# Transformer block with indexed top-k paged attention, gated convolution and MLP

A Trainium2 kernel in raw Bass, and a series of changes to it. Each change is traced through the code, then its result is given.

The kernel runs one transformer block over 1024 prompt tokens and 64 sample tokens, with one hand-written program per engine and semaphores as the only ordering between them. PE issues the projections as a list of units over six PSUM banks, and ACT and DVE empty those banks before they are reused. Index scores select 256 keys per query by a threshold search on DVE, attention then runs per head, and a convolution branch fills the other half of the mixed channels. The MLP runs in eight weight groups, with weights, activations and the normalised input each split into a high and a low part. SBUF is laid out by hand: `span` cuts views from `x_region` and `arena`, and `split` lays separate tensors over the same bytes for the MLP.

## The inputs

The reference program's inputs, by name, type and shape:

~~~text
x_prompt: float32 [1, 1024, 1024]
x_sample: float32 [8, 8, 1024]
cache_k: float32 [1, 320, 128, 8, 64]
cache_v: float32 [1, 320, 128, 8, 64]
cache_kidx: float32 [1, 320, 128, 32]
state_conv: float32 [1, 8, 2, 512]
page_table: int32 [8, 32]
rel_bias: float32 [32, 8]
g_mix: float32 [1, 1024]
w_in: float32 [1, 1024, 3368]
conv_w: float32 [1, 3, 512]
w_out: float32 [1, 1024, 1024]
g_mlp: float32 [1, 1024]
w_up: float32 [1, 1024, 4096]
w_down: float32 [1, 4096, 1024]
g_final: float32 [1024]
~~~

## The kernel

This version passes the check below. Parts that the changes do not touch are left out, as marked.

~~~python
from contextlib import ExitStack
import numpy as np
import concourse.bass as bass
from concourse import mybir
from concourse.alu_op_type import AluOpType as ALU
ACT = mybir.ActivationFunctionType
F32 = mybir.dt.float32
F32R = mybir.dt.float32r
I32 = mybir.dt.int32
BF16 = mybir.dt.bfloat16
U16 = mybir.dt.uint16
U8 = mybir.dt.uint8
AX = mybir.AxisListType.X
ds = bass.ds
P = 128
D = 1024
KT = D // P
SEQ = 1024
NB = SEQ // P
DB, DS = 8, 8
SMP = DB * DS
TOK = SEQ + SMP
PAST, PAGE = 4096, 128
NPG = PAST // PAGE
NPAIR = NPG // 2
H, HD = 8, 64
IH, ID = 8, 32
DA = H * HD
DC = D - DA
FF = 4 * D
TOPK = 256
NBUCK, MAXDIST = 32, 128
EPS = 1e-6
SCALE_Q = HD ** -0.5
SCALE_I = (ID ** -0.5) * (IH ** -0.5)
NEG = -1e30
LOW = -3.4028234663852886e38
TILES = [(t * P, min(P, TOK - t * P)) for t in range((TOK + P - 1) // P)]
NT = len(TILES)
CH = [(0, 384), (384, 384), (768, TOK - 768)]
CW = 384
C_Q, C_K, C_V, C_QI = 0, DA, 2 * DA, 3 * DA
C_KI = C_QI + IH * ID
C_BG = C_KI + ID + IH
C_CG, C_H = C_BG + DC, C_BG + 2 * DC
NIDX = ID + IH
DIN = C_H + DC
FIRST = TOPK // P
SEGW = [(i + 1) * P for i in range(FIRST, NB)]
NEWC = 2 * NPG * P // 4
SEGW.append(NEWC + SMP)
NSEG = len(SEGW)
SEGO = [sum(SEGW[:s]) for s in range(NSEG)]
SMPSEG = NSEG - 1
SCW = sum(SEGW)
TIEBITS = 13
R_GMIX, R_GMLP, R_GFIN, R_CW, R_ST = 0, KT, 2 * KT, 3 * KT, 3 * KT + 3 * (DC // P)
NROWS = R_ST + DB * 2 * (DC // P)
XW, LIMIT = KT * TOK, 52712
SBUF_BASE = 16512
K_ID, K_ONE, K_PAIR, K_M01, K_NF, K_CAUS, K_SQ = 0, 128, 256, 384, 448, 512, 768
KW = 776
def build_constants():
    import math
    r = np.arange(P)
    c = np.zeros((P, KW), np.float32)
    c[:, K_ID:K_ID + P] = np.eye(P)
    c[:, K_ONE:K_ONE + P] = 1.0
    c[:, K_PAIR:K_PAIR + P] = (r[:, None] % 64) == (r[None, :] % 64)
    q = np.arange(SMP)
    own = (q[:, None] // DS == q[None, :] // DS) & (q[None, :] <= q[:, None])
    c[:SMP, K_M01:K_M01 + SMP] = own
    c[:SMP, K_NF:K_NF + SMP] = np.where(own, 0.0, LOW)
    c[:, K_CAUS + P:K_CAUS + 2 * P] = np.where(r[None, :] <= r[:, None], 0.0, NEG)
    c[:SMP, K_SQ:K_SQ + DS] = (q[:, None] % DS) == np.arange(DS)[None, :]
    one = np.uint16(0x3F80)
    seld = np.zeros((P, DB, P), np.uint16)
    for b in range(DB):
        mine = (r[:, None] // 64 == r[None, :] // 64) & (r[:, None] % 64 // 8 == b) & (r[:, None] % 8 == r[None, :] % 8)
        seld[:, b, :] = mine * one
    own_head = ((q[:, None] // DS) == (np.arange(DA)[None, :] // HD)) * one
    def bucket(dist):
        n = np.maximum(dist, 0)
        half = NBUCK // 2
        nf = np.maximum(n, 1).astype(np.float32)
        large = half + (np.log(nf / np.float32(half)) / np.float32(math.log(MAXDIST / half))
                        * np.float32(NBUCK - half)).astype(np.int32)
        return np.where(n < half, n, np.minimum(large, NBUCK - 1))
    j = np.arange(3 * P - 1)
    ohp = (bucket(255 - j)[None, :] == np.arange(NBUCK)[:, None]).astype(np.float32)
    p = np.arange(P)
    pg2 = p // 64
    ohs = np.zeros((NBUCK, 3, DS, P), np.float32)
    for t in range(3):
        for i in range(DS):
            if t < 2:
                dist = PAST + i - ((NPG - 2 + pg2) * PAGE + (p % 64) * 2 + t)
            else:
                dist = i - (p % DS)
            ohs[:, t, i, :] = bucket(dist)[None, :] == np.arange(NBUCK)[:, None]
    col = np.arange(NEWC)
    cpair, ckg, cpg = col // 1024, (col % 1024) // 32, col % 32
    rank = np.zeros((P, NEWC + SMP), np.float32)
    key = (cpg * PAGE + ckg * 4 + cpair * 2)[None, :] + (r // 64)[:, None]
    rank[:, :NEWC] = PAST + DS - key
    rank[:64, NEWC:] = PAST + DS - (PAST + np.arange(SMP) % DS)[None, :]
    sel = np.zeros((P, DB, P), np.float32)
    for b in range(DB):
        sel[r, b, (r // 64) * 64 + b * 8 + r % 8] = 1.0
    ints = np.zeros((P, 64), np.int32)
    ints[:, :31] = 1 << (30 - np.arange(31))
    return {"c_main": c, "c_ohp": ohp, "c_ohs": ohs.reshape(NBUCK, -1), "c_rank": rank.astype(np.uint16),
            "c_sel": sel.reshape(P, -1), "c_seld": seld.reshape(P, -1), "c_bd": own_head.astype(np.uint16), "c_ints": ints,
            "c_tie": np.broadcast_to(2.0 ** (TIEBITS - 1 - np.arange(16, dtype=np.float32)), (P, 16)).copy()}
UNITS = []
# ... lines 116 to 131 left out
NFIRST = UPOS_K = next(u for u, x in enumerate(UNITS) if x[0] == "k")
UPOS = {(k, x): u for u, (k, x, _) in enumerate(UNITS)}
UCNT = []
# ... lines 135 to 138 left out
NPB = 6
LAST_OF_SLAB = {2: ("k", NT - 1), 3: ("q", (3, 2)), 4: ("bg", (0, 2)), 5: ("bg", (1, 2))}
VLAG = 10
LGN = NB * H
NSTEP = LGN + VLAG + 1
NTILE = DB * NPAIR
STEP_MAX = {H * (b + 1): b for b in range(DB)}
STEP_SUM = {H * (b + 1) + 2: b for b in range(DB)}
STEP_OUT = {H * (b + 1) + VLAG: b for b in range(DB)}
# ... lines 148 to 151 left out
STEP_ROW = {H * (i + 1) + 1: i for i in range(NB)}
STEP_TURN = {H * (i + 1) + 2: i for i in range(NB)}
def build(nc, a, outs):
    ctx = ExitStack()
    with ctx:
        def sem(name):
            return ctx.enter_context(nc.semaphore(name))
        def at(name, lo, n, dtype=F32):
            return nc.alloc_sbuf_tensor_at(name, [P, n], dtype, offset=SBUF_BASE + 4 * lo).ap()
        x_region = at("x_region", 0, XW)
        arena = at("arena", XW, LIMIT - XW)
        params = at("params", LIMIT, NROWS + CW)
        def span(lo, hi):
            assert hi <= XW or XW <= lo
            return x_region[:, lo:hi] if hi <= XW else arena[:, lo - XW:hi - XW]
        psum = ctx.enter_context(nc.psum_tensor("psum", [P, 8, 512], F32))
        btab = nc.dram_tensor("bias_scratch", [H, P, 383], F32).ap()
        wscr = nc.dram_tensor("wi_scratch", [SMP, IH], F32).ap()
        top = [0]
        def place(n, at=None):
            if at is None:
                at = top[0]
                top[0] += n
            return span(at, at + n), at
        def v3(ap, **k):
            return ap.rearrange("p (a b) -> p a b", **k)
        xT_, XAT = place(KT * TOK)
# ... lines 179 to 209 left out
        need = small[:, 40:40 + NSEG]
        ptb_, _ = place(DB * NPG)
        ptb = ptb_.bitcast(I32)
        mm = small[:, 48:50]
        gm = small[:, 50:51]
        nmx = small[:, 52:56]
        dst_, _ = place(32)
        rs8_, _ = place(16)
        rs8 = v3(rs8_, a=2)
        rinv8, _ = place(8)
        ulast_, _ = place(4 * 18)
        ulast = v3(ulast_, a=4)
        kT_, KTAT = place(4 * (TOK + 64))
        kT = v3(kT_, a=4)
        V_, VAT = place(NT * DA)
        V = v3(V_, a=NT)
        QIAT = top[0]
# ... lines 227 to 240 left out
        HR = (top[0] + 7) // 8 * 8 - 8 - 2 * CW
# ... lines 242 to 247 left out
        RQ_, _ = place(512, KTAT + 3072)
        RQ = RQ_.rearrange("p (q h r) -> p q h r", q=DS, h=H)
# ... lines 250 to 254 left out
        WB_, _ = place(1024, KTAT + 2048)
        WB = v3(WB_, a=DB)
        SEL_, _ = place(1024, KTAT + 3072)
        SEL = v3(SEL_, a=DB)
# ... lines 259 to 262 left out
        SC, SCAT = place(SCW, XAT)
# ... lines 264 to 267 left out
        RANK = span(QIAT, QIAT + 1056).bitcast(U16)
        TZ = span(QIAT + 1056, QIAT + 2112).bitcast(U16)
        cum = span(QIAT + 2112, QIAT + 2624).bitcast(U16)
        TM = span(QIAT, QIAT + 1056).bitcast(BF16)
        QB_, _ = place(2048, QIAT + 1056)
        QB = QB_.rearrange("p (b a c) -> p b a c", b=DB, a=4)
# ... lines 274 to 286 left out
        LW = NPAIR * P + SMP
        L_, LAT = place(2 * LW, XAT + SEGO[SMPSEG])
        L = v3(L_, a=2)
        own_head_u = span(LAT + 2 * LW, LAT + 2 * LW + DA // 2).bitcast(U16)
        own_head = span(LAT + 2 * LW, LAT + 2 * LW + DA // 2).bitcast(BF16)
        assert SEGO[SMPSEG] + 2 * LW + DA // 2 <= KT * TOK
        seld_u = span(KRAT + 512, KRAT + 1024).bitcast(U16)
        seld = v3(span(KRAT + 512, KRAT + 1024).bitcast(BF16), a=DB)
        PTd_, _ = place(2 * 384, SQAT)
        PTd = v3(PTd_, a=2)
        od, _ = place(DA, NTAT + 8192)
        dmax = v3(dst_[:, 0:18], a=2)
        dmx, dsw, dneg, dsum, drs = dst_[:, 18:19], dst_[:, 19:20], dst_[:, 20:22], dst_[:, 22:24], dst_[:, 24:26]
        xrow2 = [span(W0 + 1024 * t, W0 + 1024 * (t + 1)) for t in range(NT)]
        wout = v3(span(KTAT, KTAT + 8192), a=KT)
        def split(name, n, hi_at, lo_at, a):
            hi = at(name + "_hi", hi_at, n, F32R)
            lo = at(name + "_lo", lo_at, n, F32R)
            full = at(name + "_full", lo_at, n)
            return v3(hi, a=a), v3(lo, a=a), v3(full, a=a)
        HW_ = 4 * CW
        hrelu = v3(at("hrelu", HR, 2 * CW), a=2)
        MB = (KTAT + 7) // 8 * 8
        n_hi, n_lo, n_full = split("n", KT * TOK, MIXAT, NTAT, KT)
        wd_hi, wd_lo, wd_full = split("wdn", 4096, MB, MB + 4096, 4)
        h_hi, h_lo, h_full = split("h", 2 * HW_, MB + 8192, MB + 8192 + 2 * HW_, 2 * 4)
        wu_hi, wu_lo, wu_full = split("wup", 4096, MB + 12288 + 4 * HW_, MB + 8192 + 4 * HW_, KT)
        assert MB + 16384 + 4 * HW_ <= HR
        yrow = [span(MIXAT + 1024 * s, MIXAT + 1024 * (s + 1)) for s in range(2)]
        def bank(b):
            return psum[:, b, :]
        const_in, rows_in, ptab_in, pgidx_in = sem("const_in"), sem("rows_in"), sem("ptab_in"), sem("pgidx_in")
        rb_in, ohp_in, ohs_in, rows_turned = sem("rb_in"), sem("ohp_in"), sem("ohs_in"), sem("rows_turned")
        cols_ready, eps_set, x_turned, xt_dve = sem("cols_ready"), sem("eps_set"), sem("x_turned"), sem("xt_dve")
        xt_act, sq_ready, sq_used, root_ready = sem("xt_act"), sem("sq_ready"), sem("sq_used"), sem("root_ready")
# ... lines 322 to 338 left out
        kt_act, kt_dve, folded, l_done = sem("kt_act"), sem("kt_dve"), sem("folded"), sem("l_done")
        exp_done = sem("exp_done")
        wout_in, x2_turned, x2_dve, x2_act = sem("wout_in"), sem("x2_turned"), sem("x2_dve"), sem("x2_act")
        wup_in, wdn_in, wo_ready, wo_done = sem("wup_in"), sem("wdn_in"), sem("wo_ready"), sem("wo_done")
        up_ready, h_ready, dn_ready, y_done = sem("up_ready"), sem("h_ready"), sem("dn_ready"), sem("y_done")
        wup_hi, wup_lo, wdn_hi, wdn_lo, h_act = sem("wup_hi"), sem("wup_lo"), sem("wdn_hi"), sem("wdn_lo"), sem("h_act")
        pool_turns = sem("pool_turns")
        y_turned, up_relu, yr_act, yr_dve = sem("y_turned"), sem("up_relu"), sem("yr_act"), sem("yr_dve")
        x_in = [sem(f"x_in{t}") for t in range(NT)]
        x2_in = [sem(f"x2_in{t}") for t in range(NT)]
        slab_in = [sem(f"slab_in{n}") for n in range(8)]
        kring_in = [sem(f"kring_in{s}") for s in range(4)]
        vring_in = [sem(f"vring_in{s}") for s in range(4)]
# ... lines 352 to 362 left out
        def rows_of(big, smp, t):
            o, w = TILES[t]
            return big[o:o + w, :] if t < NB else smp
# ... lines 366 to 376 left out
        NIX = (NB - FIRST + 1) * IH
# ... lines 378 to 384 left out
        def stat_bank(r, c):
            return c if r == 0 else 6 + c % 2
        GROUP = [(kind, c, j) for kind, c in (("up", 0), ("up", 1), ("down", 0), ("up", 2), ("down", 1), ("down", 2))
                 for j in range(4 if kind == "up" else KT)]
        GCNT = [sum(x[0] == kind for x in GROUP[:u]) for u, (kind, _, _) in enumerate(GROUP)]
        @block.sync
        def _(sp):
# ... lines 392 to 400 left out
            for t in range(2, NT):
                sp.dma_start(xrow[t][0:TILES[t][1], :], rows_of(xp, xs, t)).then_inc(x_in[t], 16)
            sp.dma_start(ptb, a["page_table"].rearrange("b g -> (b g)").rearrange("(o n) -> o n", o=1)
                         .broadcast_to([P, DB * NPG])).then_inc(ptab_in, 16)
            sp.dma_start(pgidx, a["page_table"].rearrange("b g -> (b g)").rearrange("(c p) -> p c", p=P), allow_slow_non_contiguous=True).then_inc(pgidx_in, 16)
            sp.dma_start(rbd[0:NBUCK, :], a["rel_bias"]).then_inc(rb_in, 16)
            sp.dma_start(rb31[0:NBUCK, :], a["rel_bias"][NBUCK - 1:NBUCK, :].broadcast_to([NBUCK, H])).then_inc(rb_in, 16)
            sp.dma_start(ohp[0:NBUCK, :], a["c_ohp"]).then_inc(ohp_in, 16)
            sp.dma_start(ohs[0:NBUCK, :], a["c_ohs"]).then_inc(ohs_in, 16)
            sp.dma_start(ints, a["c_ints"]).then_inc(ptab_in, 16)
            sp.dma_start(tieb, a["c_tie"]).then_inc(ptab_in, 16)
            def load_slab(n):
                if n == 0:
                    sp.dma_start(slab[:, 0, :, 0:IH * ID + NIDX], w_in_v[:, :, C_QI:C_QI + IH * ID + NIDX]).then_inc(slab_in[0], 16)
                elif n < 4:
                    c0 = (C_V, C_K, C_Q)[n - 1]
                    sp.dma_start(slab[:, n % 2, :, :], w_in_v[:, :, c0:c0 + 512]).then_inc(slab_in[n], 16)
                else:
                    for g, c0 in enumerate((C_CG, C_H, C_BG)):
                        c0 += (n - 4) * P
                        sp.dma_start(slab[:, n % 2, :, g * P:(g + 1) * P], w_in_v[:, :, c0:c0 + P]).then_inc(slab_in[n], 16)
            load_slab(0)
            load_slab(1)
            sp.wait_ge(bt_sb, 1)
            sp.dma_start(btab, btsb[0:H, :].rearrange("h (o c) -> h o c", o=1).broadcast_to([H, P, 383])).then_inc(bt_out, 16)
            sp.wait_ge(wi_ready, 1)
            sp.dma_start(wscr, wis[0:SMP, NT - 1, :]).then_inc(wi_out, 16)
# ... lines 428 to 443 left out
            sp.wait_ge(pj_ready, len(UNITS))
            sp.wait_ge(bt_out, 16)
            sp.dma_start(nbias, bass.AP(btab.tensor, P - 1, [[382, P], [383 * P, H], [1, 2 * P]])).then_inc(nbias_in, 16)
            sp.dma_start(own_head_u[0:SMP, :], a["c_bd"]).then_inc(seld_in, 16)
# ... lines 448 to 468 left out
            for t in range(NT):
                sp.dma_start(xrow2[t][0:TILES[t][1], :], rows_of(xp, xs, t)).then_inc(x2_in[t], 16)
            sp.dma_start(wout, w_out_v).then_inc(wout_in, 16)
            sp.wait_ge(x2_turned, 2 * NT)
# ... lines 473 to 480 left out
            for t in range(NT):
                sp.wait_ge(yr_act, t + 1)
                sp.wait_ge(yr_dve, t + 1)
                sp.dma_start(rows_of(yp, ys, t), yrow[t % 2][0:TILES[t][1], :]).then_inc(yst[t % 2], 16)
            sp.wait_ge(yst[0], 16 * 5)
            sp.wait_ge(yst[1], 16 * 4)
        @block.gpsimd
        def _(pool):
            def store_k(t):
                pool.wait_ge(pj_act, UCNT[UPOS[("k", t)]])
                pool.dma_start(rows_of(kp, ks, t), krow[0:TILES[t][1], t % 2, :]).then_inc(kst[t % 2], 16)
            pool.wait_ge(pgidx_in, 16)
            pool.wait_ge(x_turned, 2 * NT)
            pool.indirect_dma_start(kx, None, cki, bass.IndirectOffsetOnAxis(ap=pgidx[:, 0:1], axis=0)).then_inc(kx_in, 16)
            pool.wait_ge(pj_act, UCNT[UPOS[("idx", NT - 1)]])
            for t in range(NT):
                pool.dma_start(rows_of(kip, kis, t), kiw[0:TILES[t][1], t, 0:ID]).then_inc(kist, 16)
            for it in range(NB - FIRST):
                pool.wait_ge(ix_acc, IH * (it + 1))
# ... lines 500 to 502 left out
            pool.wait_ge(kx_turned, 8)
            pool.indirect_dma_start(kx, None, cki, bass.IndirectOffsetOnAxis(ap=pgidx[:, 1:2], axis=0)).then_inc(kx_in, 16)
            for t in range(NT):
                pool.wait_ge(v_act, t + 1)
                pool.dma_start(rows_of(vp, vs, t), V[0:TILES[t][1], t, :]).then_inc(vst, 16)
            for t in range(NT):
                store_k(t)
# ... lines 510 to 512 left out
            pool.wait_ge(nbias_in, 16)
            pool.wait_ge(sel_done, NSEG)
            for i in range(NB):
                c0 = P if i == 0 else 0
                m = (const[:, K_CAUS + c0:K_CAUS + 2 * P] if i < FIRST
                     else seg[i - FIRST][:, (i - 1) * P:(i + 1) * P])
                for h in range(H):
                    if i:
                        pool.wait_ge(lg_max, H * (i - 1) + h + 1)
                    pool.tensor_tensor(mnear[:, h, c0:2 * P], nbias[:, h, c0:2 * P], m, ALU.add).then_inc(mnear_ready, 1)
            with pool.Fori(0, 8) as g:
                pool.wait_ge(wup_in, g * 16 + 16)
                pool.sem_inc(pool_turns, 1)
                pool.tensor_copy(wu_hi, wu_full).then_inc(wup_hi, 1)
                pool.wait_ge(wup_hi, g + 1)
                pool.sem_inc(pool_turns, 1)
                pool.tensor_tensor(wu_lo, wu_full, wu_hi, ALU.subtract).then_inc(wup_lo, 1)
                pool.wait_ge(wdn_in, g * 16 + 16)
                pool.sem_inc(pool_turns, 1)
                pool.tensor_copy(wd_hi, wd_full).then_inc(wdn_hi, 1)
                pool.wait_ge(wdn_hi, g + 1)
                pool.sem_inc(pool_turns, 1)
                pool.tensor_tensor(wd_lo, wd_full, wd_hi, ALU.subtract).then_inc(wdn_lo, 1)
            pool.wait_ge(kist, 16 * NT)
            pool.wait_ge(vst, 16 * NT)
            pool.wait_ge(kst[0], 16 * 5)
            pool.wait_ge(kst[1], 16 * 4)
            pool.wait_ge(ust, 32)
        @block.scalar
        def _(act):
            def rms(r, c):
                o, w = CH[c]
                for k in range(KT):
                    n = 24 * r + 8 * c + k
                    if n >= 2:
                        act.wait_ge(sq_used, n - 1)
                    act.activation(sq[:, n % 2, 0:w], xT[:, k, o:o + w], ACT.Square).then_inc(sq_ready, 1)
                act.wait_ge(sq_used, 24 * r + 8 * c + 8)
                if 3 * r + c >= 1:
                    act.wait_ge(norm_ready, 3 * r + c)
                act.activation(root[:, 0:w], psum[:, stat_bank(r, c), 0:w], ACT.Sqrt, bias=eps, scale=1.0 / D).then_inc(root_ready, 1)
            for t, (o, w) in enumerate(TILES):
                act.wait_ge(x_turned, 2 * t + 2)
                act.activation(xT[:, 4:8, o:o + w], bank((2 * t + 1) % 8).rearrange("p (a b) -> p a b", a=4)[:, :, 0:w],
                               ACT.Copy).then_inc(xt_act, 1)
            act.wait_ge(xt_dve, NT)
            act.wait_ge(xt_act, NT)
# ... lines 560 to 562 left out
            def unit(u):
# ... lines 564 to 589 left out
                else:
# ... lines 591 to 596 left out
                    else:
                        act.activation(ubuf[:, 2 + o:2 + SEQ], b[:, 0:SEQ - o], ACT.Copy).then_inc(act_step, 1)
                        ins = act.activation(usm[:, :, 2:10], b[:, SEQ - o:w].rearrange("p (b t) -> p b t", b=DB), ACT.Copy)
                ins.then_inc(pj_act, 1)
            for u in range(NFIRST):
                unit(u)
            for n in range(NIX):
                it = n // IH
                r, w = (P, SEGW[it]) if it < NB - FIRST else (SMP, SMP)
                act.wait_ge(ix_ready, n + 1)
                v = psum[0:r, 2 * (n % 3):2 * (n % 3) + 2, :].rearrange("p a b -> p (a b)")[:, 0:w]
                act.activation(v, v, ACT.Relu).then_inc(ix_relu, 1)
                if n % 6 == 5:
                    t = n // 6
                    if t == 0:
                        act.wait_ge(bt_out, 16)
                    act.wait_ge(v_ready, t + 1)
                    act.activation(V[0:TILES[t][1], t, :], bank(6 + t % 2)[0:TILES[t][1], :], ACT.Copy).then_inc(v_act, 1)
            for half in range(2):
                for g in range(0, 8, 2):
                    if half:
                        act.wait_ge(si_ready, 16)
                    act.wait_ge(kx_turned, 8 * half + g + 1)
                    act.activation(kiTc[:, 4 * g:4 * g + 4, :], bank(6).rearrange("p (a b) -> p a b", a=4), ACT.Copy).then_inc(kc_act, 1)
                for n in range(16 * half, 16 * half + 16):
                    act.wait_ge(si_ready, n + 1)
# ... lines 623 to 628 left out
            def kt_evac(m):
                act.wait_ge(kt_ready, m + 1)
                if m >= 2:
                    act.wait_ge(kt_used, m - 1)
                act.activation(KTb[:, (2 * m) % 4, :, :], bank(4).rearrange("p (a b) -> p a b", a=4), ACT.Copy).then_inc(kt_act, 1)
            for n in range(NSTEP):
                if VLAG <= n < LGN + VLAG:
# ... lines 636 to 655 left out
                if 1 <= n <= LGN:
# ... lines 657 to 660 left out
                    k = min(4, m // H + 1)
                    act.activation(probT[:, m % 2, 0:k, :], bank(2).rearrange("p (a b) -> p a b", a=4)[:, 0:k, :], ACT.Copy).then_inc(pt_act, 1)
            act.wait_ge(l_done, QKN[-1])
            for t, (o, w) in enumerate(TILES):
                act.wait_ge(x2_turned, 2 * t + 2)
                act.activation(xT[:, 4:8, o:o + w], bank((2 * t + 1) % 8).rearrange("p (a b) -> p a b", a=4)[:, :, 0:w],
                               ACT.Copy).then_inc(x2_act, 1)
            for c in range(3):
                act.wait_ge(wo_done, KT * (c + 1))
                rms(1, c)
            def mlp(g):
                for u, (kind, c, f) in enumerate(GROUP):
                    if kind == "down":
                        continue
                    o, w = CH[c]
                    i = GCNT[u]
                    act.wait_ge(up_ready, g * 12 + i + 1)
                    if not (isinstance(g, int) and g == 0 and i < 2):
                        act.wait_ge(h_act, g * 12 + i - 1)
                    act.activation(hrelu[:, i % 2, 0:w], bank(u % 6)[:, 0:w], ACT.Relu).then_inc(up_relu, 1)
                    if f == 0 and c == 0 and not isinstance(g, int) or f == 0 and c == 0 and g:
                        act.wait_ge(dn_ready, g * 24)
                    if f == 0 and c == 2:
                        act.wait_ge(dn_ready, g * 24 + KT)
                    act.wait_ge(up_relu, g * 12 + i + 1)
                    act.activation(h_full[:, 4 * (c % 2) + f, 0:w], hrelu[:, i % 2, 0:w], ACT.Square)
                    act.activation(h_hi[:, 4 * (c % 2) + f, 0:w], hrelu[:, i % 2, 0:w], ACT.Square).then_inc(h_act, 1)
            mlp(0)
            with act.Fori(1, 7) as g:
# ... lines 690 to 695 left out
            for t, (o, w) in enumerate(TILES):
                act.wait_ge(y_turned, 2 * t + 2)
                if t >= 2:
                    act.wait_ge(yst[t % 2], 16 * (t // 2))
                act.activation(yrow[t % 2][0:w, 512:1024], bank((2 * t + 1) % 8)[0:w, :], ACT.Copy).then_inc(yr_act, 1)
        @block.tensor
        def _(pe):
            def rms(r, c):
                o, w = CH[c]
                if r and c == 2:
                    pe.wait_ge(root_ready, 3 * r + 1)
                for k in range(KT):
                    n = 24 * r + 8 * c + k
                    pe.wait_ge(sq_ready, n + 1)
                    pe.matmul(psum[:, stat_bank(r, c), 0:w], ones, sq[:, n % 2, 0:w], start=(k == 0), stop=(k == KT - 1)).then_inc(sq_used, 1)
            pe.sem_inc(k_used, 4)
            pe.sem_inc(v_used, 4)
# ... lines 713 to 724 left out
            pe.wait_ge(xt_act, NT)
            pe.transpose(bank(7)[:, 0:NROWS], prow, ident[0:NROWS, 0:NROWS]).then_inc(rows_turned, 1)
            pe.wait_ge(rbd_ready, 1)
            pe.wait_ge(ohp_in, 16)
# ... lines 729 to 740 left out
            def unit(u):
                kind, x, e = UNITS[u]
                b = bank(u % NPB)
                if u >= NPB and not NFIRST <= u < NFIRST + NPB:
                    pe.wait_ge(pj_act if UNITS[u - NPB][2] == "act" else pj_dve, UCNT[u - NPB])
                if u == 0:
                    pe.wait_ge(norm_ready, 3)
                    pe.wait_ge(bt_sb, 1)
                if kind == "idx":
                    if x == 0:
                        pe.wait_ge(slab_in[0], 16)
                    o, w = TILES[x]
                    for k in range(KT):
                        i = pe.matmul(b[0:w, 0:NIDX], nT[:, k, o:o + w], slab[:, 0, k, IH * ID:IH * ID + NIDX], start=(k == 0), stop=(k == KT - 1))
                elif kind == "kit":
                    o, w = TILES[x]
                    pe.wait_ge(kirep_ready, x + 1)
                    i = pe.transpose(b[:, 0:w], kirep[0:w, x % 2, :], ident[0:w, 0:w])
                elif kind == "k":
                    if x == 0:
                        pe.wait_ge(slab_in[2], 16)
                    o, w = TILES[x]
                    for k in range(KT):
                        i = pe.matmul(b[0:w, :], nT[:, k, o:o + w], slab[:, 0, k, :], start=(k == 0), stop=(k == KT - 1))
                elif kind == "kt":
                    o, w = TILES[x]
                    pe.wait_ge(pj_act, UCNT[UPOS[("k", x)]])
                    for k in range(4):
                        i = pe.transpose(b[:, k * P:k * P + w], krow[0:w, x % 2, k * P:(k + 1) * P], ident[0:w, 0:w])
                else:
# ... lines 771 to 774 left out
                    elif kind == "q":
                        s, col = 1, j * P
                        if x == (0, 0):
                            pe.wait_ge(slab_in[3], 16)
                    else:
                        s, col = j % 2, P * ("cg", "h", "bg").index(kind)
                        if c == 0 and kind == "cg":
                            pe.wait_ge(slab_in[4 + j], 48)
                    for k in range(KT):
                        i = pe.matmul(b[:, 0:w], slab[:, s, k, col:col + P], nT[:, k, o:o + w], start=(k == 0), stop=(k == KT - 1))
# ... lines 785 to 789 left out
            pe.wait_ge(bs_done, 1)
            pe.wait_ge(slab_in[1], 16)
            for n in range(NIX):
                it, h = divmod(n, IH)
# ... lines 794 to 805 left out
                if n % 6 == 5:
                    t = n // 6
                    o, w = TILES[t]
                    if t >= 2:
                        pe.wait_ge(v_act, t - 1)
                    for k in range(KT):
                        i = pe.matmul(bank(6 + t % 2)[0:w, :], nT[:, k, o:o + w], slab[:, 1, k, :], start=(k == 0), stop=(k == KT - 1))
                    i.then_inc(v_ready, 1)
            pe.wait_ge(ix_acc, NIX)
            pe.wait_ge(v_act, NT)
            pe.wait_ge(qib_ready, 1)
            pe.wait_ge(wb_ready, 1)
# ... lines 818 to 829 left out
                def sums(n):
                    pe.wait_ge(si_relu, n + 1)
                    pe.matmul(bank(n % 4), WB[:, n // 4, :], relu[:, n % 2, :], start=(n < 4), stop=(n >= 28),
                              skip_group_check=True).then_inc(si_sum, 1)
# ... lines 834 to 1015 left out
            def mlp(g):
                first = isinstance(g, int) and g == 0
                last = isinstance(g, int) and g == 7
                pe.wait_ge(wup_lo, g + 1)
                for u, (kind, c, j) in enumerate(GROUP):
                    o, w = CH[c]
                    b = bank(u % 6)[:, 0:w]
                    if j == 0 and kind == "up" and first:
                        pe.wait_ge(norm_ready, 4 + c)
                    if u < 6:
                        if first:
                            pe.wait_ge(wo_done, 3 * KT - 5 + u)
                        else:
                            pe.wait_ge(y_done, g * 24 - 5 + u)
                    elif GROUP[u - 6][0] == "up":
                        pe.wait_ge(up_relu, g * 12 + GCNT[u - 6] + 1)
                    else:
                        pe.wait_ge(y_done, g * 24 + GCNT[u - 6] + 1)
                    if kind == "up":
                        col = slice(j * P, (j + 1) * P)
                        for k in range(KT):
                            pe.matmul(b, wu_hi[:, k, col], n_hi[:, k, o:o + w], start=(k == 0), stop=False)
                            pe.matmul(b, wu_hi[:, k, col], n_lo[:, k, o:o + w], start=False, stop=False)
                            i = pe.matmul(b, wu_lo[:, k, col], n_hi[:, k, o:o + w], start=False, stop=(k == KT - 1))
                        i.then_inc(up_ready, 1)
                    else:
                        if j == 0:
                            if c == 0:
                                pe.wait_ge(wdn_lo, g + 1)
                            pe.wait_ge(h_ready, g * 12 + 4 * (c + 1))
                        col = slice(j * P, (j + 1) * P)
                        for f in range(4):
                            hf = 4 * (c % 2) + f
                            pe.matmul(b, wd_hi[:, f, col], h_hi[:, hf, 0:w], start=(f == 0), stop=False)
                            pe.matmul(b, wd_hi[:, f, col], h_lo[:, hf, 0:w], start=False, stop=False)
                            i = pe.matmul(b, wd_lo[:, f, col], h_hi[:, hf, 0:w], start=False, stop=(f == 3))
                        i.then_inc(dn_ready, 1)
                    if first and u == 3:
                        rms(1, 2)
                    if last and (kind, c, j) == ("down", 1, KT - 1):
                        rms(2, 0)
                if last:
                    rms(2, 1)
                    rms(2, 2)
# ... lines 1060 to 1077 left out
        def _(dve):
            steps = [0, 0]
            def link(ins):
                ins.then_inc(dve_step, 1)
                steps[1] += 1
                dve.wait_ge(dve_step, steps[0] + steps[1])
            def rms(r, c):
                o, w = CH[c]
                dve.wait_ge(root_ready, 3 * r + c + 1)
                link(dve.reciprocal(root[:, 0:w], root[:, 0:w]))
                for k in range(KT):
                    i = dve.scalar_tensor_tensor(out=(n_full if r == 1 else nT)[:, k, o:o + w], in0=xT[:, k, o:o + w], scalar=colsT[:, r * KT + k:r * KT + k + 1],
                                                 in1=root[:, 0:w], op0=ALU.mult, op1=ALU.mult)
                if r == 1:
                    link(i)
                    link(dve.tensor_copy(n_hi[:, :, o:o + w], n_full[:, :, o:o + w]))
                    i = dve.tensor_tensor(n_lo[:, :, o:o + w], n_full[:, :, o:o + w], n_hi[:, :, o:o + w], ALU.subtract)
                i.then_inc(norm_ready, 1)
            dve.memset(eps, EPS).then_inc(eps_set, 1)
            for t, (o, w) in enumerate(TILES):
                dve.wait_ge(x_turned, 2 * t + 1)
                dve.tensor_copy(xT[:, 0:4, o:o + w], bank((2 * t) % 8).rearrange("p (a b) -> p a b", a=4)[:, :, 0:w]).then_inc(xt_dve, 1)
            dve.wait_ge(rows_turned, 1)
            link(dve.tensor_copy(colsT, bank(7)[:, 0:NROWS]))
            dve.tensor_copy(mm[:, 0:1], colsT[:, 0:1]).then_inc(cols_ready, 1)
            dve.wait_ge(rb_in, 32)
            dve.tensor_tensor(rbd[0:NBUCK, :], rbd[0:NBUCK, :], rb31[0:NBUCK, :], ALU.subtract).then_inc(rbd_ready, 1)
# ... lines 1105 to 1118 left out
            def kirep_make(t):
                w = TILES[t][1]
                dve.wait_ge(pj_act, UCNT[UPOS[("idx", t)]])
                if t >= 2:
                    dve.wait_ge(pj_ready, UPOS[("kit", t - 2)] + 1)
                dve.tensor_copy(kirep[0:w, t % 2, :].rearrange("p (a b) -> p a b", a=4),
                                kiw[0:w, t:t + 1, 0:ID].broadcast_to([w, 4, ID])).then_inc(kirep_ready, 1)
            def unit(u):
                kind, x, e = UNITS[u]
# ... lines 1128 to 1131 left out
                if kind == "h":
# ... lines 1133 to 1150 left out
                    for j in range(3):
# ... lines 1152 to 1158 left out
                        else:
                            dve.scalar_tensor_tensor(out=yp_, in0=ubuf[:, 2:2 + SEQ], scalar=cw, in1=yp_, op0=ALU.mult, op1=ALU.add)
                            dve.scalar_tensor_tensor(out=ys_, in0=usm[:, :, 2:10], scalar=cw, in1=ys_, op0=ALU.mult, op1=ALU.add).then_inc(conv_done, 1)
                            dve.wait_ge(conv_done, ch + 1)
                else:
                    dst = mixT[:, 4 + ch, o:o + w]
                    dve.tensor_tensor(dst, b[:, 0:w], dst, ALU.mult).then_inc(pj_dve, 1)
            def conv_in(ch):
                for c in range(3):
                    unit(UPOS[("h", (ch, c))])
            def conv_out(ch):
                for c in range(3):
                    unit(UPOS[("bg", (ch, c))])
# ... lines 1172 to 1210 left out
            dve.wait_ge(sel_in, 16)
            dve.tensor_tensor(WB, SEL, wcol.rearrange("p (b o) -> p b o", o=1).broadcast_to([P, DB, P]), ALU.mult).then_inc(wb_ready, 1)
            for half in range(2):
                for g in range(1, 8, 2):
# ... lines 1215 to 1227 left out
            def both_halves():
                dve.tensor_copy(cnt2[0:64, 0:1], cnt[64:128, SMPSEG:NSEG])
                link(dve.tensor_copy(cnt2[64:128, 0:1], cnt[0:64, SMPSEG:NSEG]))
                link(dve.tensor_tensor(dc, dc, cnt2[:, 0:1], ALU.add))
            def count(op, cmp_):
                for s in [SMPSEG] + list(range(SMPSEG)):
                    i = dve.tensor_scalar(junk[:, SEGO[s]:SEGO[s] + SEGW[s]], seg[s], cmp_[:, s:s + 1], None, op, op1=ALU.add, accum_out=cnt[:, s:s + 1])
                link(i)
                both_halves()
            count(ALU.is_ge, cand)
            link(dve.tensor_scalar(thri, cnt, float(TOPK), -1.0, ALU.is_ge, ALU.add))
            def loop(lo, hi, per, body):
                base = steps[1]
                with dve.Fori(lo, hi) as it:
# ... lines 1242 to 1276 left out
            for pair in range(2):
                dve.tensor_scalar(TM[:, 0:NEWC].rearrange("p (g m a) -> p g m a", g=NPG, a=2)[:, :, :, pair],
                                  smp[:, pair * 1024:(pair + 1) * 1024].rearrange("p (m g) -> p g m", g=NPG),
                                  -1.0, -NEG, ALU.add, ALU.mult)
            dve.memset(TM[64:128, NEWC:NEWC + SMP], NEG)
            dve.tensor_scalar(TM[0:64, NEWC:NEWC + SMP], smp[0:64, NEWC:NEWC + SMP], -1.0, -NEG, ALU.add, ALU.mult).then_inc(sel_done, 1)
            for s in range(SMPSEG):
                w = SEGW[s]
                th = thr[:, s:s + 1]
                e, cu = eqb[:, 0:w], cum[:, 0:w]
                link(dve.tensor_scalar(e, seg[s], th, None, ALU.is_equal))
                link(dve.tensor_tensor_scan(cu, ones[:, 0:1].broadcast_to([P, w]), e, 0.0, ALU.mult, ALU.add))
                link(dve.scalar_tensor_tensor(out=e, in0=cu, scalar=need[:, s:s + 1], in1=e, op0=ALU.is_gt, op1=ALU.mult))
                link(dve.scalar_tensor_tensor(out=seg[s], in0=seg[s], scalar=th, in1=e, op0=ALU.is_lt, op1=ALU.add))
                dve.tensor_scalar(seg[s], seg[s], NEG, None, ALU.mult).then_inc(sel_done, 1)
                if s == 1:
                    conv_in(2)
                if s == 4:
                    conv_out(2)
            conv_in(3)
            conv_out(3)
            dve.wait_ge(ulast_turned, 1)
            dve.wait_ge(kst[0], 16 * 5)
            dve.wait_ge(kst[1], 16 * 4)
            dve.tensor_copy(urow_[0:18, :], bank(6)[0:18, :]).then_inc(urow_ready, 1)
            link(dve.memset(QB_, 0.0))
            for e in range(2):
                for k in range(4):
                    h = 2 * k + e
                    i = dve.tensor_copy(QB[64 * e:64 * e + 64, :, k, 8 * h:8 * h + 8],
                                        mixT[64 * e:64 * e + 64, k, SEQ:TOK].rearrange("p (b q) -> p b q", b=DB))
            i.then_inc(qb_ready, 1)
            dve.wait_ge(ust, 32)
            def logit_max(n):
                i_, h = divmod(n, H)
                w = (i_ + 1) * P
                dve.wait_ge(lg_ready, n + 1)
                if n:
                    dve.wait_ge(lg_max, n)
                if h == 0:
                    dve.wait_ge(mnear_ready, H * i_ + H)
                if n >= 2:
                    dve.wait_ge(pt_ready, ptc[n - 1])
                if n >= 4:
                    dve.wait_ge(p_ready, n - 3)
                v = psum[:, 0:2, :].rearrange("p a b -> p (a b)")
                far = max(0, w - 2 * P)
                c0 = 2 * P - (w - far)
                pr = prob[:, n % 2, :]
                if far:
                    m = seg[i_ - FIRST][:, 0:far]
                    dve.tensor_tensor_reduce(pr[:, 0:far], v[:, 0:far], m, 1.0, LOW, ALU.add, ALU.max, mm[:, 0:1]).then_inc(dve_step, 1)
                    steps[1] += 1
                    link(dve.tensor_tensor_reduce(pr[:, far:w], v[:, far:w], mnear[:, h, c0:2 * P], 1.0, LOW, ALU.add, ALU.max, mm[:, 1:2]))
                    dve.tensor_reduce(nmx[:, n % 4:n % 4 + 1], mm, AX, ALU.max, negate=True).then_inc(lg_max, 1)
                else:
                    link(dve.tensor_tensor_reduce(pr[:, far:w], v[:, far:w], mnear[:, h, c0:2 * P], 1.0, LOW, ALU.add, ALU.max, mm[:, 1:2]))
                    dve.tensor_scalar(nmx[:, n % 4:n % 4 + 1], mm[:, 1:2], -1.0, None, ALU.mult).then_inc(lg_max, 1)
            def turn(n):
                i_, h = divmod(n, H)
# ... lines 1337 to 1341 left out
            def block_row(i_):
# ... lines 1343 to 1347 left out
                dve.tensor_tensor(arow.rearrange("p (h d) -> p h d", h=H), bank(3).rearrange("p (h d) -> p h d", h=H),
                                  rinv8.rearrange("p (h o) -> p h o", o=1).broadcast_to([P, H, HD]), ALU.mult).then_inc(arow_ready, 1)
            def block_cols(i_):
                dve.wait_ge(arow_turned, i_ + 1)
                dve.tensor_copy(mixT[:, 0:4, i_ * P:(i_ + 1) * P], bank(2).rearrange("p (a b) -> p a b", a=4)).then_inc(blk_done, 1)
            def kt_evac(m):
                dve.wait_ge(k_used, m + 5)
                if m >= 2:
                    dve.wait_ge(kt_used, m - 1)
                dve.tensor_copy(KTb[:, (2 * m + 1) % 4, :, :], bank(5).rearrange("p (a b) -> p a b", a=4)).then_inc(kt_dve, 1)
            def swap_halves(src):
                dve.tensor_copy(dsw[0:64, :], src[64:128, :])
                link(dve.tensor_copy(dsw[64:128, :], src[0:64, :]))
# ... lines 1361 to 1422 left out
            def mlp(g):
                for u, (kind, c, j) in enumerate(GROUP):
                    o, w = CH[c]
                    i = GCNT[u]
                    if kind == "up":
                        hf = 4 * (c % 2) + j
                        dve.wait_ge(h_act, g * 12 + i + 1)
                        dve.tensor_tensor(h_lo[:, hf, 0:w], h_full[:, hf, 0:w], h_hi[:, hf, 0:w], ALU.subtract).then_inc(h_ready, 1)
                    else:
                        dve.wait_ge(dn_ready, g * 24 + i + 1)
                        if not isinstance(g, int) or g:
                            dve.wait_ge(y_done, g * 24 + i - 23)
                        dve.tensor_tensor(xT[:, j, o:o + w], bank(u % 6)[:, 0:w], xT[:, j, o:o + w], ALU.add).then_inc(y_done, 1)
                    if isinstance(g, int) and g == 7 and (kind, c, j) == ("down", 2, 1):
                        rms(2, 0)
# ... lines 1438 to 1449 left out
NAMES = ["x_prompt", "x_sample", "cache_k", "cache_v", "cache_kidx", "state_conv", "page_table", "rel_bias",
         "g_mix", "w_in", "conv_w", "w_out", "g_mlp", "w_up", "w_down", "g_final"]
OUTS = [(1, SEQ, D), (DB, DS, D), (1, 1, SEQ, H, HD), (1, 1, SEQ, H, HD), (1, 1, SEQ, ID), (1, 1, 2, DC),
        (1, DB, DS, H, HD), (1, DB, DS, H, HD), (1, DB, DS, ID), (1, DB, 2, DC)]
def kernel(**inputs):
# ... lines 1455 to 1460 left out
    for n, v in given.items():
        arrays[f"in_{n}"] = v
        aps[n] = nc.dram_tensor(f"in_{n}", v.shape, mybir.dt.from_np(v.dtype), kind="ExternalInput").ap()
    outs = [nc.dram_tensor(f"out_{i}", s, F32, kind="ExternalOutput").ap() for i, s in enumerate(OUTS)]
# ... lines 1465 to 1468 left out
~~~

## The check

Each version is built for the chip and then run in the instruction-level simulator with its race detector on. The run must end, and the outputs must be finite and agree with the reference within bounds. A version can fail by a data race (a PSUM bank conflict among them), a semaphore race, a deadlock, NaN or inf, wrong values, a read of memory that it has not written, or a refusal by the build. The simulator fills memory that was never written with NaN and refuses most reads of bytes that still belong to an earlier tile.

## Change 1, to the kernel above

~~~diff
--- before.py
+++ after.py
@@ -312,7 +312,7 @@
         h_hi, h_lo, h_full = split("h", 2 * HW_, MB + 8192, MB + 8192 + 2 * HW_, 2 * 4)
         wu_hi, wu_lo, wu_full = split("wup", 4096, MB + 12288 + 4 * HW_, MB + 8192 + 4 * HW_, KT)
         assert MB + 16384 + 4 * HW_ <= HR
-        yrow = [span(MIXAT + 1024 * s, MIXAT + 1024 * (s + 1)) for s in range(2)]
+        yrow = [arena[:, MIXAT + 1024 * s:MIXAT + 1024 * (s + 1)] for s in range(2)]
         def bank(b):
             return psum[:, b, :]
         const_in, rows_in, ptab_in, pgidx_in = sem("const_in"), sem("rows_in"), sem("ptab_in"), sem("pgidx_in")
@@ -1086,7 +1086,7 @@
                 dve.wait_ge(root_ready, 3 * r + c + 1)
                 link(dve.reciprocal(root[:, 0:w], root[:, 0:w]))
                 for k in range(KT):
-                    i = dve.scalar_tensor_tensor(out=(n_full if r == 1 else nT)[:, k, o:o + w], in0=xT[:, k, o:o + w], scalar=colsT[:, r * KT + k:r * KT + k + 1],
+                    i = dve.scalar_tensor_tensor(out=nT[:, k, o:o + w], in0=xT[:, k, o:o + w], scalar=colsT[:, r * KT + k:r * KT + k + 1],
                                                  in1=root[:, 0:w], op0=ALU.mult, op1=ALU.mult)
                 if r == 1:
                     link(i)
~~~

The change slices both `yrow` buffers directly from `arena` at `MIXAT` instead of through `span`, and makes DVE's `rms` write its product to `nT` in every round. Two things are to be checked: whether the words that `arena[:, MIXAT + 1024 * s:...]` covers hold nothing still in use when the output rows are written, and whether `nT` and `n_full` name the same bytes for the split in round 1.

`span` returns `arena[:, lo - XW:hi - XW]` for words above `XW`, which is `KT * TOK` = 8704. The plain slice drops the subtraction, so both rows move up by 8704 words, from the start of `n_hi` to the words just behind its end. ACT's write to `yrow` stands after its `mlp` groups, behind `act.wait_ge(y_turned, 2 * t + 2)`, so this displacement plays no part before the final output.

`nT` is a view of `arena`. `n_full` is a tensor of its own, made by `at(name + "_full", lo_at, n)` at `NTAT`, over the same bytes. In round 1 the eight `scalar_tensor_tensor` instructions of each chunk now write through `nT`, which leaves those bytes with `arena`. After `link(i)`, `dve.tensor_copy(n_hi[:, :, o:o + w], n_full[:, :, o:o + w])` reads them as `n_full`, with no write under that name in between.

The simulator refuses most reads of bytes that belong to another tensor, this `tensor_copy`'s among them, here at the first chunk of round 1. A chip keeps no such ownership; `link(i)` orders the product before this copy, so the copy itself would be unharmed there.

Verdict: it reads memory that it has not written, or goes out of bounds.

Result: the version read memory that it had not written, or went out of bounds.

~~~text
RuntimeError: Attempt to read data for sbuf tensor n_full_55 (id: 12) accessed memory that's potentially conflicting with
  - arena_50 (line 160, 
~~~

## Change 2, to the kernel above

~~~diff
--- before.py
+++ after.py
@@ -1280,20 +1280,6 @@
                                   -1.0, -NEG, ALU.add, ALU.mult)
             dve.memset(TM[64:128, NEWC:NEWC + SMP], NEG)
             dve.tensor_scalar(TM[0:64, NEWC:NEWC + SMP], smp[0:64, NEWC:NEWC + SMP], -1.0, -NEG, ALU.add, ALU.mult).then_inc(sel_done, 1)
-            for s in range(SMPSEG):
-                w = SEGW[s]
-                th = thr[:, s:s + 1]
-                e, cu = eqb[:, 0:w], cum[:, 0:w]
-                link(dve.tensor_scalar(e, seg[s], th, None, ALU.is_equal))
-                link(dve.tensor_tensor_scan(cu, ones[:, 0:1].broadcast_to([P, w]), e, 0.0, ALU.mult, ALU.add))
-                link(dve.scalar_tensor_tensor(out=e, in0=cu, scalar=need[:, s:s + 1], in1=e, op0=ALU.is_gt, op1=ALU.mult))
-                link(dve.scalar_tensor_tensor(out=seg[s], in0=seg[s], scalar=th, in1=e, op0=ALU.is_lt, op1=ALU.add))
-                dve.tensor_scalar(seg[s], seg[s], NEG, None, ALU.mult).then_inc(sel_done, 1)
-                if s == 1:
-                    conv_in(2)
-                if s == 4:
-                    conv_out(2)
-            conv_in(3)
             conv_out(3)
             dve.wait_ge(ulast_turned, 1)
             dve.wait_ge(kst[0], 16 * 5)
@@ -1307,6 +1293,15 @@
                                         mixT[64 * e:64 * e + 64, k, SEQ:TOK].rearrange("p (b q) -> p b q", b=DB))
             i.then_inc(qb_ready, 1)
             dve.wait_ge(ust, 32)
+            def prompt_mask(s):
+                w = SEGW[s]
+                th = thr[:, s:s + 1]
+                e, cu = eqb[:, 0:w], cum[:, 0:w]
+                link(dve.tensor_scalar(e, seg[s], th, None, ALU.is_equal))
+                link(dve.tensor_tensor_scan(cu, ones[:, 0:1].broadcast_to([P, w]), e, 0.0, ALU.mult, ALU.add))
+                link(dve.scalar_tensor_tensor(out=e, in0=cu, scalar=need[:, s:s + 1], in1=e, op0=ALU.is_gt, op1=ALU.mult))
+                link(dve.scalar_tensor_tensor(out=seg[s], in0=seg[s], scalar=th, in1=e, op0=ALU.is_lt, op1=ALU.add))
+                dve.tensor_scalar(seg[s], seg[s], NEG, None, ALU.mult).then_inc(sel_done, 1)
             def logit_max(n):
                 i_, h = divmod(n, H)
                 w = (i_ + 1) * P
~~~

The change takes the prompt-segment masking loop out of DVE's straight-line program, along with its `conv_in(2)`, `conv_out(2)` and `conv_in(3)` calls, and defines the masking as `prompt_mask(s)`. Two things are to be checked: whether the convolution units for `ch` 2 and 3 all still run in the order their consumers need, and whether every `seg[s]` is masked and `sel_done` reaches `NSEG` for gpsimd's wait.

`conv_in(ch)` makes DVE empty the three `h` banks of `ch`, and `conv_out(ch)` the three `bg` banks. The deletion drops `conv_in(2)`, `conv_out(2)` and `conv_in(3)`, nine evacuations, and keeps `conv_out(3)`. PE has `NPB` = 6 banks and holds unit `u` until `UCNT[u - NPB]` is reached. The kernel empties `ch` 2 before `ch` 3 and `h` before `bg`.

PE can run at most five units past `("h", (2, 0))`; the sixth needs that unit's increment of `pj_dve`, which `conv_in(2)` supplied. DVE instead goes straight to `conv_out(3)`, whose first `tensor_tensor` reads the product of `("bg", (3, 0))`, at least nine units past `("h", (2, 0))`. The next `pj_dve` increment sits on that instruction. PE waits for DVE and DVE for PE.

`NSEG` is 7. The sample mask raises `sel_done` once and the deleted loop gave the other six; `prompt_mask` is defined but the diff adds no call. That second fault would stop `pool.wait_ge(sel_done, NSEG)` at 1. It is met later: gpsimd first needs `nbias_in`, which SP issues only after `pj_ready` reaches `len(UNITS)`.

Verdict: it deadlocks.

Result: the version deadlocked.

~~~text
DeadlockException: Deadlock detected!
simulate(): machine quiescent with 8 timeline(s) still parked — deadlock:
  Core 0: PE waits for DVE, DVE waits for PE.
  The program has branches, so an instruction said to be still to come may never run.
  Core 0: PE is stuck at I-3850 (EventSemaphore, just before kernel.py:784): pj_dve (Sem119) is 21 and must be >= 22. DVE I-11885 (TensorTensor, kernel.py:1165) would add 1, but DVE is stuck at it; 2 more instructions would add to it.
  Core 0: DVE is stuck at I-11885 (TensorTensor, kernel.py:1165): pj_ready (Sem117) is 81 and must be >= 88. PE I-3858 (Matmult, kernel.py:784) would add 1, but comes 8 instructions after I-3850, where PE is stuck; 8 more instructions would add to it.
[cut]
~~~

## Change 3, to the kernel above

~~~diff
--- before.py
+++ after.py
@@ -57,7 +57,6 @@
 R_GMIX, R_GMLP, R_GFIN, R_CW, R_ST = 0, KT, 2 * KT, 3 * KT, 3 * KT + 3 * (DC // P)
 NROWS = R_ST + DB * 2 * (DC // P)
 XW, LIMIT = KT * TOK, 52712
-SBUF_BASE = 16512
 K_ID, K_ONE, K_PAIR, K_M01, K_NF, K_CAUS, K_SQ = 0, 128, 256, 384, 448, 512, 768
 KW = 776
 def build_constants():
@@ -156,11 +155,9 @@
     with ctx:
         def sem(name):
             return ctx.enter_context(nc.semaphore(name))
-        def at(name, lo, n, dtype=F32):
-            return nc.alloc_sbuf_tensor_at(name, [P, n], dtype, offset=SBUF_BASE + 4 * lo).ap()
-        x_region = at("x_region", 0, XW)
-        arena = at("arena", XW, LIMIT - XW)
-        params = at("params", LIMIT, NROWS + CW)
+        x_region = ctx.enter_context(nc.sbuf_tensor("x_region", [P, XW], F32))
+        arena = ctx.enter_context(nc.sbuf_tensor("arena", [P, LIMIT - XW], F32))
+        params = ctx.enter_context(nc.sbuf_tensor("params", [P, NROWS + CW], F32))
         def span(lo, hi):
             assert hi <= XW or XW <= lo
             return x_region[:, lo:hi] if hi <= XW else arena[:, lo - XW:hi - XW]
@@ -213,7 +210,6 @@
         mm = small[:, 48:50]
         gm = small[:, 50:51]
         nmx = small[:, 52:56]
-        dst_, _ = place(32)
         rs8_, _ = place(16)
         rs8 = v3(rs8_, a=2)
         rinv8, _ = place(8)
@@ -295,17 +291,18 @@
         PTd_, _ = place(2 * 384, SQAT)
         PTd = v3(PTd_, a=2)
         od, _ = place(DA, NTAT + 8192)
+        dst_, _ = place(32, SQAT + 768)
         dmax = v3(dst_[:, 0:18], a=2)
         dmx, dsw, dneg, dsum, drs = dst_[:, 18:19], dst_[:, 19:20], dst_[:, 20:22], dst_[:, 22:24], dst_[:, 24:26]
         xrow2 = [span(W0 + 1024 * t, W0 + 1024 * (t + 1)) for t in range(NT)]
         wout = v3(span(KTAT, KTAT + 8192), a=KT)
         def split(name, n, hi_at, lo_at, a):
-            hi = at(name + "_hi", hi_at, n, F32R)
-            lo = at(name + "_lo", lo_at, n, F32R)
-            full = at(name + "_full", lo_at, n)
+            hi = nc.alloc_sbuf_tensor_at(name + "_hi", [P, n], F32R, offset=4 * hi_at).ap()
+            lo = nc.alloc_sbuf_tensor_at(name + "_lo", [P, n], F32R, offset=4 * lo_at).ap()
+            full = nc.alloc_sbuf_tensor_at(name + "_full", [P, n], F32, offset=4 * lo_at).ap()
             return v3(hi, a=a), v3(lo, a=a), v3(full, a=a)
         HW_ = 4 * CW
-        hrelu = v3(at("hrelu", HR, 2 * CW), a=2)
+        hrelu = v3(nc.alloc_sbuf_tensor_at("hrelu", [P, 2 * CW], F32, offset=4 * HR).ap(), a=2)
         MB = (KTAT + 7) // 8 * 8
         n_hi, n_lo, n_full = split("n", KT * TOK, MIXAT, NTAT, KT)
         wd_hi, wd_lo, wd_full = split("wdn", 4096, MB, MB + 4096, 4)
@@ -1086,7 +1083,7 @@
                 dve.wait_ge(root_ready, 3 * r + c + 1)
                 link(dve.reciprocal(root[:, 0:w], root[:, 0:w]))
                 for k in range(KT):
-                    i = dve.scalar_tensor_tensor(out=(n_full if r == 1 else nT)[:, k, o:o + w], in0=xT[:, k, o:o + w], scalar=colsT[:, r * KT + k:r * KT + k + 1],
+                    i = dve.scalar_tensor_tensor(out=nT[:, k, o:o + w], in0=xT[:, k, o:o + w], scalar=colsT[:, r * KT + k:r * KT + k + 1],
                                                  in1=root[:, 0:w], op0=ALU.mult, op1=ALU.mult)
                 if r == 1:
                     link(i)
~~~

The change allocates `x_region`, `arena` and `params` with `nc.sbuf_tensor`, drops `SBUF_BASE` from the fixed offsets, moves `dst_` to `SQAT + 768`, and makes `rms` always write `nT`. Two things are to be checked: whether the words at `SQAT + 768` are free while `dst_` is in use, and whether `alloc_sbuf_tensor_at` offsets such as `4 * lo_at` address the bytes of the matching spans, `n_full` those of `nT`.

`PTd_` takes 2 * 384 = 768 words from `SQAT`, and `dst_` now takes the 32 words directly behind them, so these two do not overlap. What decides lies in the offsets.

The three regions need 8704 + 44008 + 484 = 53196 words, 212784 bytes per partition. The Trainium skill's page "SBUF — State Buffer" gives 229376 bytes, 16384 of them reserved for DMA descriptors. The kernel's base of 16512 leaves 80 bytes above `params`, so the reserve lies at the bottom, and `nc.sbuf_tensor` puts `x_region` above it. The fixed offsets count from byte 0, as `SBUF_BASE + 4 * lo` shows; `4 * lo_at` now omits at least 16384 bytes. `n_full` therefore starts at least 4096 words below `nT` and lies over bytes of other buffers.

In round 1 `rms` writes the product to `nT`, and after `link(i)` `dve.tensor_copy` reads `n_full`, which nothing has written under that name. Its first bytes still belong to another tensor, and the read is refused. A chip would be harmed too: `n_hi` would be made from the wrong bytes.

Verdict: it reads memory that it has not written, or goes out of bounds.

Result: the version read memory that it had not written, or went out of bounds.

~~~text
RuntimeError: Attempt to read data for sbuf tensor n_full_52 (id: 12) accessed memory that's potentially conflicting with
  - x_region (line 158, 
~~~
